# Transformer layer with modulated norms, differential and stick-breaking attention, squared-ReLU feed-forward

A Trainium2 kernel in Tile, and a series of changes to it. Each change is traced through the code, then its result is given.

The kernel handles 1024 prompt rows and 64 sample rows as nine row blocks in three column groups (`GRP`). `split` turns an fp32 operand into a high part and a remainder, and TensorE adds their products in PSUM. The first modulation rows, the first projections and the normalized blocks `xn` are prepared first. Then a list of `Diff`, `Stick` and `Sample` steps runs, in which one step's `apply` is merged with the next step's `score` while `Filler` feeds in pending projections. Slots per tag (`BUFS`) and two PSUM banks for each of four tags bound what is live, and the tracked reads and writes of tiles order the engines and DMAs.

## The inputs

The reference program's inputs, by name, type and shape:

~~~text
x_prompt: float32 [1, 1024, 1024]
x_sample: float32 [1, 64, 1024]
c_prompt: float32 [1, 1024]
c_sample: float32 [1, 1024]
cache_diff_k: float32 [1, 1, 1024, 4, 128]
cache_diff_v: float32 [1, 1, 1024, 4, 128]
cache_sb_k: float32 [1, 1, 1024, 8, 64]
cache_sb_v: float32 [1, 1, 1024, 8, 64]
w_ada: float32 [1, 1024, 6144]
b_ada: float32 [1, 6144]
g_pre_mix: float32 [1, 1024]
g_post_mix: float32 [1, 1024]
w_in: float32 [1, 1024, 3072]
lambda_q1: float32 [1, 64]
lambda_k1: float32 [1, 64]
lambda_q2: float32 [1, 64]
lambda_k2: float32 [1, 64]
diff_subln_g: float32 [1, 128]
w_out: float32 [1, 1024, 1024]
g_pre_ffn: float32 [1, 1024]
g_post_ffn: float32 [1, 1024]
w_up: float32 [1, 1024, 4096]
w_down: float32 [1, 4096, 1024]
~~~

## The kernel

This version passes the check below. Parts that the changes do not touch are left out, as marked.

~~~python
from contextlib import ExitStack
from itertools import chain
import numpy as np
import concourse.bass as bass
import concourse.tile as tile
from concourse import mybir
from concourse.masks import make_identity
F32 = mybir.dt.float32
F32R = mybir.dt.float32r
BF16 = mybir.dt.bfloat16
AF = mybir.ActivationFunctionType
ALU = mybir.AluOpType
P = 128
D = 1024
KT = D // P
TP = 1024
TS = 64
PAST = 1024
DFF = 4096
EPS = 1e-6
LAM_INIT = 0.2
BIG = 1e30
GRP = ((0, 384), (384, 384), (768, 320))
NTT = 9
def fr(ap):
    return ap.bitcast(F32)
def build(tc, I, O):
    nc = tc.nc
    ctx = ExitStack()
    sb = ctx.enter_context(tc.tile_pool(name="sb", bufs=1))
    pp = ctx.enter_context(tc.tile_pool(name="pp", bufs=2, space=bass.MemoryType.PSUM))
    dr = ctx.enter_context(tc.tile_pool(name="dr", bufs=1, space=bass.MemoryType.DRAM))
    at = tc.tile_pool(name="at", bufs=1)
    atp = at.__enter__()
    BUFS = dict(h=5, hs=1, w=6, raw=3, qk=10, v=2, s=11)
    def big(name, tag, shape, dt=F32R):
        return sb.tile(shape, dt, tag=tag, name=name, bufs=BUFS[tag])
    def small(shape, name, tag, dt=F32, bufs=2):
        return sb.tile(shape, dt, tag=tag, name=name, bufs=bufs)
    def brief(shape, name, tag, dt=F32, bufs=2):
        return atp.tile(shape, dt, tag=tag, name=name, bufs=bufs)
    def bank(name, tag):
        return pp.tile([P, 512], F32, tag=tag, name=name)
    load = nc.sync.dma_start
    mm = nc.tensor.matmul
    def split(src, hi, lo, eh=None, el=None):
        (eh or nc.scalar.copy)(hi, src)
        (el or nc.vector).tensor_tensor(lo, src, fr(hi), ALU.subtract)
    def halves(name, n=2):
        return [big(f"{name}_{i}", "s", [P, 512], F32) for i in range(n)]
    ident = sb.tile([P, P], F32, name="ident")
    make_identity(nc, ident)
    mhalf = sb.tile([P, 1], F32, name="mhalf")
    nc.vector.memset(mhalf, -0.5)
    zero = brief([P, P], "zero", "od", bufs=1)
    nc.vector.memset(zero, 0.0)
    def rstd(ss, rows, name, add=EPS, inv=1.0 / D):
        r = small([P, 1], name, "rs", bufs=4)
        nc.gpsimd.tensor_scalar(r[:rows], ss, inv, add, ALU.mult, ALU.add)
        nc.gpsimd.tensor_tensor(r[:rows], r[:rows], mhalf[:rows], ALU.pow)
        return r
    def sumsq(srcs, rows, name, scratch):
        ss = small([P, 2], name, "ss", bufs=4)
        for i, (a, jk) in enumerate(zip(srcs, scratch)):
            nc.scalar.activation(jk[:rows, : a.shape[-1]], a, AF.Square, accum_out=ss[:rows, i : i + 1])
        if len(srcs) == 2:
            nc.gpsimd.tensor_tensor(ss[:rows, 0:1], ss[:rows, 0:1], ss[:rows, 1:2], ALU.add)
        return ss[:rows, 0:1]
    x_p = I["x_prompt"].rearrange("b t d -> (b t) d")
    x_s = I["x_sample"].rearrange("b t d -> (b t) d")
    def x_rows(m):
        return (x_p[m * P : (m + 1) * P, :], P) if m < 8 else (x_s, TS)
    def load_halves(tiles, src, rows):
        for i, t in enumerate(tiles):
            load(t[:rows], src[:, 512 * i : 512 * i + 512])
    def pair(name, g):
        return [big(f"{name}{c}{g}", *(("hs", [P, KT, 320]) if (c, g) == ("l", 2) else ("h", [P, KT, 384]))) for c in "hl"]
    def group_tiles(name):
        return [pair(name, g) for g in range(3)]
    def load_halves(tiles, src, rows):
        for i, t in enumerate(tiles):
            load(t[:rows], src[:, 512 * i : 512 * i + 512])
    def load_x(m):
        src, rows = x_rows(m)
        x = big(f"x{m}", "qk" if m < 8 else "v", [P, 1024], F32)
        load(x[:rows], src)
        return [x[:, :512], x[:, 512:]]
# ... lines 88 to 90 left out
    w_ada = I["w_ada"][0].rearrange("(k p) n -> p k n", p=P)
    eh = [big(f"ae{i}", "h", [P, 3, 4, 256], F32) for i in range(2)]
    ada_raws = {}
    def ada_raw(q, part, half):
        n = 4 * q + 2 * part + half
        if n < 10:
            raw = big(f"ar{q}{part}{half}", "qk", [P, 4, 256], F32)
        else:
            raw = eh[(n - 10) // 3][:, (n - 10) % 3]
        c0 = D * part + 256 * q
        load(raw, w_ada[:, 4 * half : 4 * half + 4, c0 : c0 + 256])
        ada_raws[c0, half] = raw
    for half in range(2):
        ada_raw(0, 0, half)
    cs = brief([49, P], "cs", "mx", bufs=1)
    sel = sb.tile([P, 2], F32, name="sel")
# ... lines 107 to 109 left out
    )] + [lambda: load(sel, I["sel"])]
    xn = []
    for m in range(3):
        xn.append(halves(f"x{m}"))
        for i in range(2):
            load(xn[m][i], x_p[m * P : (m + 1) * P, 512 * i : 512 * i + 512])
            few.pop(0)()
    def norm_inplace(xs, m):
        rows = x_rows(m)[1]
        jk = [small([P, 512], f"jk{m}{i}", "ah") for i in range(2)]
        r = rstd(sumsq([x[:rows] for x in xs], rows, f"ssa{m}", jk), rows, f"rsa{m}")
        for x in xs:
            nc.vector.tensor_scalar(x[:rows], x[:rows], r[:rows], None, ALU.mult)
    def rows_T(x, rows, name, tag="tr"):
        ps = bank(f"pt{name}", tag)
        for i in range(4):
            nc.tensor.transpose(ps[:, i * P : i * P + rows], x[:rows, i * P : (i + 1) * P], ident[:rows, :rows])
        return ps.rearrange("p (k c) -> p k c", k=4)[:, :, :rows]
# ... lines 128 to 130 left out
    sc = sb.tile([P, KT, 32], F32, name="sc")
    nc.gpsimd.memset(sc, 0.0)
    sg = sb.tile([P, KT, 2], F32, name="sg")
    nc.scalar.activation(sg, cv, AF.Sigmoid)
    nc.vector.tensor_tensor(sc[:, :, 0:2], sg, cv, ALU.mult)
    colT = sb.tile([P, 24], F32, name="colT")
    colE = brief([P, 24], "colE", "ms", bufs=1)
    gsub = sb.tile([P, 1], F32, name="gsub")
    def few_columns():
        ps = bank("pcol", "pj")
        nc.tensor.transpose(ps[:, :49], cs, ident[:49, :49])
        nc.vector.tensor_copy(colE, ps[:, 24:48])
        nc.vector.tensor_copy(colT, ps[:, :24])
        nc.vector.tensor_scalar(gsub, ps[:, 48:49], 1.0 - LAM_INIT, None, ALU.mult)
    gD = dr.tile([2, 2, D], F32, name="gD")
    def ada_rows(c0, name, ps=None, between=()):
        if ps is None:
            ps = bank("pa" + name, "pj")[:, :256]
        for q in range(2):
            raw = ada_raws.get((c0, q))
            if raw is None:
                raw = big(f"ar{name}{q}", "raw", [P, 4, 256], F32)
                load(raw, w_ada[:, 4 * q : 4 * q + 4, c0 : c0 + 256])
            if q == 1 and between:
                between.pop()()
            for i in range(4):
                mm(ps[32 * i : 32 * i + 32], lhsT=sc[:, 4 * q + i, :], rhs=raw[:, i, :], start=(q == 0), stop=(q == 1), skip_group_check=True)
            yield 0.5
        return ps
    def sum_to_columns(R, n, name):
        ps = bank(name, "pj")
        for i in range(n):
            mm(ps[:, 2 * i : 2 * i + 2], lhsT=R[:, i * P : (i + 1) * P], rhs=sel, start=True, stop=True)
        return ps[:, 0 : 2 * n].rearrange("p (k j) -> p k j", j=2)
    def modulation(first, cols, name):
        A, B = (sb.tile([P, KT, 2], F32, name=x + name) for x in "AB")
        def gen():
            for q in range(4):
                ks = slice(2 * q, 2 * q + 2)
                for part in range(2):
                    nm = f"{name}{q}{part}"
                    c0 = first + D * part + 256 * q
                    ps = yield from ada_rows(c0, nm)
                    R = big("R" + nm, "s", [P, 512], F32)[:, :256]
                    nc.vector.tensor_copy(R, ps)
                    v = sum_to_columns(R, 2, "pc" + nm)
                    col = lambda c: cols[:, c : c + 2].unsqueeze(2).broadcast_to([P, 2, 2])
                    o = (B, A)[part][:, ks, :]
                    nc.vector.tensor_tensor(o, v, col(8 + (c0 - first) // P), ALU.add)
                    if part:
                        nc.vector.scalar_tensor_tensor(o, o, 1.0, col(2 * q), ALU.add, ALU.mult)
                    yield None
        return A, B, gen()
    def gate_rows(first, gpost, name, slot, tags):
        for q in range(4):
            cols = slice(256 * q, 256 * q + 256)
            ps = yield from ada_rows(first + 256 * q, f"{name}{q}")
            R, G = (sb.tile([P, 512], F32, tag=t, name=f"{x}{name}{q}", bufs=BUFS.get(t, 2)) for x, t in zip("RG", tags))
            for i, a in enumerate((I["b_ada"][0, first + 256 * q : first + 256 * q + 256], gpost[0, cols])):
                load(G[0:2, 256 * i : 256 * i + 256], a.partition_broadcast(2))
            nc.vector.tensor_copy(R[:, :256], ps)
            ps = bank(f"pg{name}{q}", "pj")
            mm(ps[0:2, :256], lhsT=sel, rhs=R[:, :256], start=True, stop=True)
            r = R[0:2, 256:]
            nc.vector.tensor_tensor(r, ps[0:2, :256], G[0:2, :256], ALU.add)
            nc.vector.tensor_tensor(r, r, G[0:2, 256:], ALU.mult)
            load(gD[slot, :, cols], r)
            yield 0.5
            yield None
    def gate(name, slot, tag):
        GG = big("G" + name, tag, [P, 2, 1024], F32)
        for j, rows in ((0, P), (1, TS)):
            load(GG[:rows, j], gD[slot, j].partition_broadcast(rows))
        return GG
    def split_T(x, half, dst, m, rows):
        g, off = m // 3, (m % 3) * P
        ks = slice(4 * half, 4 * half + 4)
        hi, lo = (a[:, ks, off : off + rows] for a in dst[g])
        split(x[:, :, :rows], hi, lo)
        if m == 8:
            nc.vector.tensor_tensor(dst[g][0][:, ks, 320:384], x[:, :, :rows], fr(hi), ALU.subtract)
    def modulated(ps, half, m, A, B, dst, name):
        rows, j = x_rows(m)[1], int(m == 8)
        xt = small([P, 512], f"xt{name}{half}", "al").rearrange("p (k c) -> p k c", k=4)
        for i in range(4):
            k = 4 * half + i
            o, a, b = xt[:, i, :rows], A[:, k, j : j + 1], B[:, k, j : j + 1]
            if i % 2 == 0:
                nc.vector.tensor_scalar(o, ps[:, i], a, b, ALU.mult, ALU.add)
            else:
                nc.scalar.activation(o, ps[:, i], AF.Identity, bias=b, scale=a)
        split_T(xt, half, dst, m, rows)
    def modulated_T(xn, m, A, B, dst, name):
        for half in range(2):
            modulated(rows_T(xn[half], x_rows(m)[1], f"{name}{half}"), half, m, A, B, dst, name)
    def drain(gen):
        for _ in gen:
            pass
    w_in = I["w_in"][0].rearrange("(k p) n -> p k n", p=P)
    def weights(src, shape, name, tags=("w", "w"), el=None):
        raw = big(name + "r", "raw", shape, F32)
        hi, lo = big(name + "h", tags[0], shape), big(name + "l", tags[1], shape)
        load(raw, src)
        split(raw, hi, lo, el=el or nc.gpsimd)
        return hi, lo
    def dense_T(ps, w, act, g, ks=range(KT)):
        n = GRP[g][1]
        (wh, wl), (hh, hl) = w, act[g]
        for k in ks:
            mm(ps[:, :n], lhsT=wh[:, k, :], rhs=hh[:, k, :n], start=(k == 0), stop=False)
            mm(ps[:, :n], lhsT=wh[:, k, :], rhs=hl[:, k, :n], start=False, stop=False)
            mm(ps[:, :n], lhsT=wl[:, k, :], rhs=hh[:, k, :n], start=False, stop=(k == 7))
            yield 3 * n / 2400
    def unit_cols(u):
        return (u * P, 512 + u * P, 1024 + u * P) if u < 4 else tuple(1536 + 512 * i + (u - 4) * P for i in range(3))
    def proj_weights(u, i):
        c = unit_cols(u)[i]
        return weights(w_in[:, :, c : c + P], [P, KT, P], f"w{'qkv'[i]}{u}", el=nc.vector if u == 0 else None)
    PW = {}
    hT = group_tiles("h1")
    A1, B1 = (sb.tile([P, KT, 2], F32, name=n) for n in ("A1", "B1"))
    def columns(ps, q):
        R = big(f"Rm{q}", "s", [P, 512], F32)
        nc.vector.tensor_copy(R, ps)
        v = sum_to_columns(R, 4, f"pcm{q}")
        col = lambda c: colE[:, c + 2 * q : c + 2 * q + 2].unsqueeze(2).broadcast_to([P, 2, 2])
        a, b = A1[:, 2 * q : 2 * q + 2, :], B1[:, 2 * q : 2 * q + 2, :]
        nc.vector.tensor_tensor(a, v[:, 2:4], col(16), ALU.add)
        nc.vector.tensor_tensor(b, v[:, 0:2], col(8), ALU.add)
        nc.vector.scalar_tensor_tensor(a, a, 1.0, col(0), ALU.add, ALU.mult)
    def block_T(g, k, tag):
        ps = bank(f"px{g}{k}", tag)
        for m in range(3 * g, 3 * g + 3):
            rows, off = x_rows(m)[1], (m % 3) * P
            nc.tensor.transpose(ps[:, off : off + rows], xn[m][k // 4][:rows, (k % 4) * P : (k % 4 + 1) * P], ident[:rows, :rows])
        return ps
    def block_mod(ps, g, k, el=None, on_act=False):
        n = GRP[g][1]
        xt = small([P, 512], f"xt{g}{k}", "al")
        for j, c in ((0, slice(0, min(n, TP - GRP[g][0]))), (1, slice(256, 320)))[: 1 + (g == 2)]:
            a, b = A1[:, k, j : j + 1], B1[:, k, j : j + 1]
            if on_act and j == 0:
                nc.scalar.activation(xt[:, c], ps[:, c], AF.Identity, bias=b, scale=a)
            else:
                nc.vector.tensor_scalar(xt[:, c], ps[:, c], a, b, ALU.mult, ALU.add)
        hi, lo = (t[:, k, :n] for t in hT[g])
        split(xt[:, :n], hi, lo, el=el)
        if g == 2:
            nc.vector.tensor_tensor(hT[g][0][:, k, 320:384], xt[:, 256:320], fr(hi[:, 256:320]), ALU.subtract)
    for m in range(3):
        norm_inplace(xn[m], m)
    PS = [bank(f"p0{i}", tag) for i, tag in enumerate(("tr", "qk", "pv"))]
    px = {}
    def first(k):
        for i in range(3):
            drain(dense_T(PS[i], PW[0, i], hT, 0, (k,)))
    few_columns()
    w0 = [big(f"w{i}0r", "raw", [P, KT, P], F32) for i in range(3)]
    for i in range(3):
        PW[0, i] = big(f"w{i}0h", "w", [P, KT, P]), big(f"w{i}0l", "w", [P, KT, P])
    def first_weights(half, up=False):
        ks = slice(4 * half, 4 * half + 4)
        for i in range(3):
            c = unit_cols(0)[i]
            if up:
                load(w0[i][:, ks], w_in[:, ks, c : c + P])
                continue
            split(w0[i][:, ks], *(t[:, ks] for t in PW[0, i]), el=nc.vector)
    for q in range(4):
        for part, half in ((0, 0), (0, 1), (1, 0), (1, 1)):
            if q + part:
                ada_raw(q, part, half)
        if q < 2:
            first_weights(q, True)
    pend = []
    for q in range(4):
        if q < 2:
            first_weights(q)
        for k in (2 * q, 2 * q + 1):
            px[k] = block_T(0, k, ("tr", "qk", "pv")[k % 3])
        ps = bank(f"pam{q}", "pj")
        for part in range(2):
            drain(ada_rows(D * part + 256 * q, f"m{q}{part}", ps[:, 256 * part : 256 * part + 256], pend))
        def work(ps=ps, q=q):
            columns(ps, q)
            for k in (2 * q, 2 * q + 1):
                block_mod(px[k], 0, k, None, k % 2 == 1)
        pend.append(work)
        if q == 3:
            pend.pop()()
        elif q >= 1:
            first(2 * q - 2)
            first(2 * q - 1)
    for k in range(4, KT):
        first(k)
    xn += [load_x(m) for m in range(3, NTT)]
    lam4 = small([P, 4, 64], "lam4", "ah")
    for i, n in enumerate(("lambda_q1", "lambda_k1", "lambda_q2", "lambda_k2")):
        load(lam4[:, i, :], I[n][0].partition_broadcast(P))
    nlam = sb.tile([P, 1], F32, name="nlam")
    lsum = sb.tile([P, 2], F32, name="lsum")
    for i in range(2):
        nc.vector.tensor_tensor(lam4[:, 2 * i, :], lam4[:, 2 * i, :], lam4[:, 2 * i + 1, :], ALU.mult)
        nc.scalar.activation(lam4[:, 2 * i + 1, :], lam4[:, 2 * i, :], AF.Copy, accum_out=lsum[:, i : i + 1])
    nc.scalar.activation(lsum, lsum, AF.Exp)
    nc.vector.tensor_tensor(nlam, lsum[:, 1:2], lsum[:, 0:1], ALU.subtract)
    nc.vector.tensor_scalar(nlam, nlam, -LAM_INIT, None, ALU.add)
    sgn = sb.tile([P, 1], F32, name="sgn")
    nc.vector.memset(sgn, 1.0)
    nc.vector.tensor_copy(sgn[64:128], nlam[64:128])
    mixD = dr.tile([KT, P, TP + TS], F32, name="mixD")
    xD = dr.tile([NTT, P, D], F32, name="xD")
    smD = dr.tile([8, P, 2, TS], F32, name="smD")
    smV = dr.tile([8, TS, P], F32, name="smV")
    bd = atp.tile([P, 2, P], F32R, name="bd")
    for i in range(2):
        nc.scalar.copy(bd[:, i, :], zero)
    QZ = [sb.tile([P, 2 * P], F32R, name=f"qz{m}") for m in range(2)]
# ... lines 349 to 351 left out
    def pad_queries(u, m, t):
        r = slice(64 * m, 64 * m + 64)
        nc.gpsimd.tensor_copy(QZ[m][r], fr(U[u]["Q"][m][r, P * t : P * t + 2 * P]))
    def family(u):
        return (0, u * P) if u < 4 else (1, (u - 4) * P)
# ... lines 357 to 360 left out
    def natural(f, u, g, out, name):
        fam, uc = family(u)
        c0, n = GRP[g]
        nt = 3 if g < 2 else 2
        pt = bank("pn" + name, "pv")
        for i in range(nt):
            nc.tensor.transpose(pt[:, i * P : (i + 1) * P], f[:, i * P : (i + 1) * P], ident)
# ... lines 368 to 377 left out
    U = [dict() for _ in range(8)]
    vlast = sb.tile([P, 1], F32, name="vlast")
    def proj_q(u, g, wq):
        c0, n = GRP[g]
        qs = -0.125 if u < 4 else 0.125
        if g == 0:
            U[u]["Q"] = [big(f"Q{u}{m}", "qk", [P, TP]) for m in range(2)]
        Q = U[u]["Q"]
        if u + g:
# ... lines 387 to 391 left out
        for m in range(2):
            r, o = slice(64 * m, 64 * m + 64), slice(64 - 64 * m, 128 - 64 * m)
            nc.scalar.mul(Q[m][r, c0 : c0 + w], ps[r, :w], qs)
            nc.vector.scalar_tensor_tensor(Q[m][o, c0 : c0 + w], ps[r, :w], qs, fr(Q[m][r, c0 : c0 + w]), ALU.mult, ALU.subtract)
        if g == 2:
            qsm = brief([P, TS], f"qsm{u}", "ms", bufs=1)
            nc.scalar.mul(qsm, ps[:, 256:320], qs)
            load(smD[u, :, 0, :], qsm)
    def proj_k(u, g, wk):
        c0, n = GRP[g]
        if g == 0:
            U[u]["Kd"] = [big(f"K{u}{m}", "qk", [P, TP]) for m in range(2)]
            U[u]["Kl"] = big(f"Kl{u}", "qk", [P, TP])
        Kd, Kl = U[u]["Kd"], U[u]["Kl"]
        if u + g:
# ... lines 407 to 410 left out
        w = min(n, TP - c0)
        cols = slice(c0, c0 + w)
        kf = small([P, 384], f"kf{u}{g}", "kf", bufs=2)
        nc.scalar.copy(kf[:, :n], ps[:, :n])
        for m in range(2):
            r, o = slice(64 * m, 64 * m + 64), slice(64 - 64 * m, 128 - 64 * m)
            nc.scalar.copy(Kd[m][r, cols], ps[r, :w])
            nc.scalar.copy(Kd[m][o, cols], ps[r, :w])
            nc.vector.tensor_tensor(Kl[r, cols], ps[r, :w], fr(Kd[m][r, cols]), ALU.subtract)
        if g == 2:
            load(smD[u, :, 1, :], kf[:, 256:320])
        natural(kf, u, g, kout, f"k{u}{g}")
        yield 0.33
    def proj_v(u, g, wv):
        c0, n = GRP[g]
        if g == 0:
            U[u]["V"] = big(f"V{u}", "v", [P, 8, 2, P])
        V = U[u]["V"]
        if u + g:
            ps = bank(f"pv{u}{g}", "pj")
            yield from dense_T(ps, wv, hT, g)
        else:
# ... lines 433 to 436 left out
        if u >= 4:
            df = small([P, 384], f"df{u}{g}", "kf", bufs=2)
            if g == 0:
                nc.gpsimd.tensor_copy(df[:, 0:1], vf[:, 0:1])
            else:
                nc.gpsimd.tensor_tensor(df[:, 0:1], vf[:, 0:1], vlast, ALU.subtract)
            nc.gpsimd.tensor_tensor(df[:, 1:w], vf[:, 1:w], vf[:, 0 : w - 1], ALU.subtract)
            if g < 2:
                nc.gpsimd.tensor_copy(vlast, vf[:, w - 1 : w])
        ptv, o = natural(vf, u, g, vout, f"v{u}{g}")
        if g == 2:
            load(smV[u], o[:TS, 2])
        ms = slice(3 * g, min(3 * g + 3, 8))
        if u >= 4:
            yield 0.33
# ... lines 452 to 457 left out
            h_, l_ = V[:, ms, 0, :], V[:, ms, 1, :]
        else:
            q4 = V.rearrange("p m a (b d) -> p m (a b) d", b=2)
            h_, l_ = q4[:, ms, 0::3, :], q4[:, ms, 1:3, :]
            src = src.rearrange("p t (a d) -> p t a d", a=2)
        split(src, h_, l_)
        yield 0.33
    def proj(u, g):
        for i, f in enumerate((proj_q, proj_k, proj_v)):
            if (u, i) not in PW:
                PW[u, i] = proj_weights(u, i)
            for n, c in enumerate(f(u, g, PW[u, i])):
                yield c
                if u == 0 and g == 1:
                    n += (0, 8, 17)[i]
                    if n >= 5 and (n - 5) % 2 == 0 and (n - 5) // 2 < KT:
                        k = (n - 5) // 2
                        block_mod(block_T(2, k, "tr"), 2, k, nc.gpsimd, k % 2 == 1)
                        yield 0.4
            if g == 2 and u < 7:
                PW[u + 1, i] = proj_weights(u + 1, i)
    def ready_1():
        for m in range(3, 6):
            norm_inplace(xn[m], m)
        for k in range(KT):
            block_mod(block_T(1, k, "tr"), 1, k, nc.gpsimd, k % 2 == 1)
    def qk(u, m, t, c0, w, name):
        S = U[u]
        ps = bank(name, "qk")
        qt = slice(P * t, P * t + P)
        mm(ps[:, :w], lhsT=S["Q"][m][:, qt], rhs=S["Kd"][m][:, c0 : c0 + w], start=True, stop=False)
        mm(ps[:, :w], lhsT=QZ[m][:, (t % 2) * P : (t % 2 + 1) * P], rhs=S["Kl"][:, c0 : c0 + w], start=False, stop=True)
        return ps[:, :w]
    def chunks(W):
        return [(c, min(512, W - c)) for c in range(0, W, 512)]
    def transposed(srcs, name, kr=P):
        pt = bank("pt" + name, "tr")
        for i, a in enumerate(srcs):
            nc.tensor.transpose(pt[:kr, i * P : (i + 1) * P], a, ident)
        n = len(srcs) * P
        ah, al = (small([P, 512], f"{x}{name}", x, F32R, bufs=2) for x in ("ah", "al"))
        split(pt[:kr, :n], ah[:kr, :n], al[:kr, :n])
        return ah, al
    def apply_rows(po, parts, values):
        n = sum(len(p[0]) for p in parts)
        done = 0
        pend = []
        def times(ah, al, blocks, kr):
            nonlocal done
            for i in range(len(blocks)):
                v = values(done)
                mm(po[:, 0:256], lhsT=ah[:kr, i * P : (i + 1) * P], rhs=v.rearrange("p a d -> p (a d)"), start=(done == 0), stop=False, skip_group_check=True)
                mm(po[:, 0:P], lhsT=al[:kr, i * P : (i + 1) * P], rhs=v[:, 0, :], start=False, stop=(done == n - 1), skip_group_check=True)
                done += 1
# ... lines 512 to 524 left out
    def exp_rows(e, mn, l):
        for i, a in enumerate(e):
            nc.scalar.activation(a, a, AF.Exp, bias=mn, scale=-1.0, accum_out=l[:, i : i + 1])
        for i in range(1, len(e)):
            nc.vector.tensor_tensor(l[:, 0:1], l[:, 0:1], l[:, i : i + 1], ALU.add)
    def to_mix(od, rows, mx, name):
        pt = bank(f"pm{name}", "pv")
        nc.tensor.transpose(pt[:, :rows], od[:rows], ident[:rows, :rows])
        nc.scalar.activation(mx, pt[:, :rows], AF.Copy, scale=gsub)
    mixes = {}
    class Diff:
        def __init__(self, u, t):
            self.u, self.t, self.name = u, t, f"{u}_{t}"
            self.cost = 0.33 * (t + 1) + 0.8 * (1 + t // 4) + 0.1
        def ready(self):
            if self.t % 2 == 0:
                for m in range(2):
                    pad_queries(self.u, m, self.t)
        def score(self):
            u, t = self.u, self.t
            if t == 0:
                tables[u] = big(f"T{u}", "raw", [P, 1024], F32)
                load(tables[u], I["dist"][u])
            T = tables[u]
            ch = chunks(P * (t + 1))
            self.e, self.l = [], []
            for m in range(2):
# ... lines 552 to 554 left out
                for c, (c0, w) in enumerate(ch):
                    ps = qk(u, m, t, c0, w, f"pz{self.name}{m}{c}")
                    o = 896 - P * t + c0
                    nc.vector.tensor_tensor_reduce(
# ... lines 559 to 569 left out
        def apply(self):
            u, t = self.u, self.t
            V = U[u]["V"]
# ... lines 573 to 576 left out
                def pre(e0=e0, e1=e1):
                    nc.vector.scalar_tensor_tensor(e0, e1, self.cf, e0, ALU.mult, ALU.add)
# ... lines 579 to 589 left out
        def finish(self):
            u, t = self.u, self.t
            if t % 2 == 0:
                mixes[u] = brief([P, 256], f"mx{self.name}", "mx", bufs=1)
            mx = mixes[u]
            to_mix(self.od, P, mx[:, (t % 2) * P : (t % 2 + 1) * P], self.name)
            if t % 2 == 1:
                load(mixD[u, :, (t - 1) * P : (t + 1) * P], mx)
    def stick(s, kp):
        n = len(s)
        for c in reversed(range(n)):
            w = s[c].shape[-1]
            k = kp[c][:, (1 if c == 0 else 0) : w][:, ::-1]
            nc.vector.tensor_tensor_scan(k, k, k, 1.0 if c == n - 1 else kp[c + 1][:, 0:1], ALU.mult, ALU.bypass)
            nc.vector.tensor_tensor(s[c][:, : w - 1], s[c][:, : w - 1], kp[c][:, 1:w], ALU.mult)
            if c < n - 1:
                nc.gpsimd.tensor_tensor(s[c][:, w - 1 : w], s[c][:, w - 1 : w], kp[c + 1][:, 0:1], ALU.mult)
    def taken(s, kp):
        n = len(s)
        for c in reversed(range(n)):
            k, d = kp[c][:, ::-1], s[c][:, ::-1]
            nc.vector.tensor_tensor_scan(d, k, d, 0.0 if c == n - 1 else s[c + 1][:, 0:1], ALU.mult, ALU.add)
    def earlier(s, kp, n):
        for a, f in ((s, 0.0), (kp, 1.0)):
            nc.gpsimd.affine_select(a, a, pattern=[[-1, n]], compare_op=ALU.is_gt, fill=f, base=0, channel_multiplier=1)
    class Stick:
        def __init__(self, u, q, hd):
            self.u, self.q, self.hd, self.name = u, q, hd, f"{u}_{q}{hd}"
            self.cost = 0.22 * (4 * q + 3) + 0.43 * (q + 1) + 0.1
        def ready(self):
            pad_queries(self.u, self.hd, 2 * self.q)
# ... lines 621 to 635 left out
        def apply(self):
            u, q, hd = self.u, self.q, self.hd
            r, o = slice(64 * hd, 64 * hd + 64), slice(64 - 64 * hd, 128 - 64 * hd)
            V = U[u]["V"]
            po = bank(f"po{self.name}", "pv")
            pend = []
            def times(jp, ah, al):
                for i in range(2):
                    j = 2 * jp + i
                    v = V[:, j, hd, :]
                    lone = j == 2 * q + 1
                    out = po[:, P:256] if lone else po[:, 0:256]
                    cc = slice(256, 384) if lone else slice(256 * i, 256 * i + 256)
                    mm(out, lhsT=v, rhs=ah[:, cc], start=(j == 0), stop=False, skip_group_check=True)
                    mm(out, lhsT=v, rhs=al[:, cc], start=False, stop=lone, skip_group_check=True)
# ... lines 651 to 670 left out
        def finish(self):
            pass
    ck = [I[n].rearrange("l b (t p) h d -> p (l b t) (h d)", p=P) for n in ("cache_diff_k", "cache_sb_k")]
    cvv = [I[n].rearrange("l b (t p) h d -> p (l b t) (h d)", p=P) for n in ("cache_diff_v", "cache_sb_v")]
    SCH = ((0, 512), (512, 512), (1024, 64))
    class Sample:
        def __init__(self, u):
            self.u, self.name, self.cost = u, f"S{u}", 6.3
        def ready(self):
            pass
        def cache(self):
# ... lines 682 to 707 left out
            V = []
# ... lines 709 to 713 left out
        def products(self, c):
            w = SCH[c][1]
            ps = bank(f"pz{self.name}{c}", "qk")
            h_, l_ = self.keys[c]
            mm(ps[:, :w], lhsT=bd[:, 0, :], rhs=h_, start=True, stop=False)
            mm(ps[:, :w], lhsT=bd[:, 0, :], rhs=l_, start=False, stop=False)
            mm(ps[:, :w], lhsT=bd[:, 1, :], rhs=h_, start=False, stop=True)
            return ps[:, :w]
        def row(self, n):
            return halves(f"{n}{self.u}") + [brief([P, TS], f"{n}t{self.u}", "stl", bufs=2)]
        def score(self):
            u = self.u
            yield from self.cache()
            if u < 4:
                T = self.row("Ts")
# ... lines 729 to 742 left out
            else:
# ... lines 744 to 749 left out
                for hd in range(2):
                    r = slice(64 * hd, 64 * hd + 64)
                    earlier(s[2][r], kp[2][r], TS)
                stick(s, kp)
            self.s = s
        def apply(self):
            u, s = self.u, self.s
            po = bank(f"po{self.name}", "pv")
            parts = [([s[c][:, i * P : (i + 1) * P] for i in range(4)], P, f"{self.name}{c}", None) for c in range(2)]
            yield from apply_rows(po, parts + [([s[2]], TS, f"{self.name}2", None)], self.V)
            o2 = brief([P, 256], f"so2{u}", "so2", bufs=1)
            od = brief([P, P], f"sod{u}", "od", bufs=1)
            if u < 4:
# ... lines 763 to 767 left out
                r = rstd(sumsq([od[:TS]], TS, f"sss{u}", [o3]), TS, f"srs{u}", inv=1.0 / P)
                nc.gpsimd.tensor_scalar(od[:TS], od[:TS], r[:TS], None, ALU.mult)
            else:
                nc.scalar.copy(o2, po[:, 0:256])
                for hd in range(2):
                    r = slice(64 * hd, 64 * hd + 64)
                    nc.vector.tensor_tensor(od[r, 0:64], o2[r, 64 * hd : 64 * hd + 64], o2[r, 128 + 64 * hd : 192 + 64 * hd], ALU.add)
            self.od = od
        def finish(self):
            u = self.u
            ms = brief([P, TS], f"ms{u}", "ms", bufs=1)
            if u < 4:
                to_mix(self.od, TS, ms, self.name)
            else:
                pt = bank(f"pm{self.name}", "tr")
                nc.tensor.transpose(pt[:64, :P], self.od[:, 0:64], ident)
                nc.scalar.copy(ms[0:64], pt[0:64, 0:64])
                nc.scalar.copy(ms[64:128], pt[0:64, 64:128])
            load(mixD[u, :, TP:], ms)
    class Filler:
        def __init__(self):
            self.todo, self.debt = [], 0.0
        def add(self, gen, cost, name=None):
            self.todo.append([gen, cost, name])
        def left(self):
            return sum(x[1] for x in self.todo)
        def spend(self, c):
            self.debt += c
            while self.debt > 0 and self.todo:
                x = next(self.todo[0][0], None)
                if x is None:
                    self.todo.pop(0)
                else:
                    self.todo[0][1] -= x
                    self.debt -= x
            if not self.todo:
                self.debt = 0.0
        def cost_to(self, name):
            c = 0.0
            for x in self.todo:
                c += x[1]
                if x[2] == name:
                    return c
            return 0.0
        def until(self, name):
            while any(x[2] == name for x in self.todo):
                drain(self.todo.pop(0)[0])
                self.debt = 0.0
    def merge(a, b):
        a, b = iter(a), iter(b)
        while True:
            x, y = next(a, None), next(b, None)
            if x is None and y is None:
                return
            yield (x or 0.0) + (y or 0.0)
    A2, B2, mod2 = modulation(3 * D, colT, "m2")
    fill = Filler()
    sections = []
    for u in range(4):
        sections.append([Diff(u, t) for t in range(8)])
    for u in range(4, 8):
        sections.append([Stick(u, q, hd) for q in range(4) for hd in range(2)])
    for u in range(7):
        if u != 3:
            sections[u + 1].insert((1,1,2,2,1,1,2)[u], Sample(u))
    sections[3].append(Sample(3))
    sections[7].insert(8, Sample(7))
    steps = [st for sec in sections for st in sec]
    need = []
    for u in range(8):
        sec = [st for st in sections[u] if not isinstance(st, Sample)]
        for st, g in zip((sec[0], sec[2], sec[6]), range(3)):
            need.append((steps.index(st), (u, g)))
    cost = [st.cost for st in steps]
    drain(proj(0, 0))
    ready_1()
    for m in range(6, 9):
        norm_inplace(xn[m], m)
    rows = chain(gate_rows(2 * D, I["g_post_mix"], "r1", 0, ("s", "s")), mod2)
    rows2 = gate_rows(5 * D, I["g_post_ffn"], "r2", 1, ("s", "s"))
    def some(rows, n):
        for c in rows:
            if c is None:
                n -= 1
                if n == 0:
                    return
            else:
                yield c
    for u in range(8):
        for g in range(3):
            if u + g:
                fill.add(proj(u, g), 12, (u, g))
            if u > 1 and g < 2:
                fill.add(some(rows, 1), 1)
    steps[0].ready()
    drain(steps[0].score())
    prev = None
    for j, st in enumerate(steps):
        nxt = steps[j + 1] if j + 1 < len(steps) else None
        for i, mark in need:
            if i == j + 1:
                fill.until(mark)
        ratio = max([fill.cost_to(mark) / sum(cost[j : i - 1]) for i, mark in need if i > j + 1 and sum(cost[j : i - 1]) > 0] + [0.0])
        if nxt is not None:
            nxt.ready()
        for c in merge(st.apply(), nxt.score() if nxt is not None else ()):
            fill.spend(c * ratio)
        if prev is not None:
            prev.finish()
        prev = st
    for x in fill.todo:
        drain(x[0])
    prev.finish()
    wo = []
    w_out = I["w_out"][0].rearrange("(k p) n -> p k n", p=P)
    for k in range(KT):
        wo.append(weights(w_out[:, k, :], [P, 1024], f"wo{k}", ("w", "w") if k < 3 else ("qk", "qk"), el=nc.gpsimd))
    mT = group_tiles("m")
    for g, (c0, n) in enumerate(GRP):
        hi, lo = mT[g]
        for k in range(KT):
            st = big(f"mst{g}{k}", "s", [P, 512], F32)
            load(st[:, :n], mixD[k, :, c0 : c0 + n])
            split(st[:, :n], hi[:, k, :n], lo[:, k, :n])
            if g == 2:
                nc.vector.tensor_tensor(hi[:, k, 320:384], st[:, 256:320], fr(hi[:, k, 256:320]), ALU.subtract)
    GG1 = gate("g1", 0, "v")
    h2 = [None] * 3
    pend = []
    def tail_T(m, xn):
        g = m // 3
        if h2[g] is None:
            h2[g] = pair("h2", g)
        modulated_T(xn, m, A2, B2, h2, f"b{m}")
    for m in range(NTT):
        g, off = m // 3, (m % 3) * P
        hi, lo = mT[g]
        src, rows = x_rows(m)
        x = halves(f"xr{m}")
        load_halves(x, src, rows)
        pss = []
        for i in range(2):
            ps = bank(f"py{m}{i}", "qk" if i else "pv")
            cols = slice(512 * i, 512 * i + 512)
            for k in range(KT):
                wh, wl = wo[k]
                mm(ps, lhsT=hi[:, k, off : off + P], rhs=wh[:, cols], start=(k == 0), stop=False)
                mm(ps, lhsT=hi[:, k, off : off + P], rhs=wl[:, cols], start=False, stop=(m == 8 and k == 7))
                if m < 8:
                    mm(ps, lhsT=lo[:, k, off : off + P], rhs=wh[:, cols], start=False, stop=(k == 7))
            pss.append(ps)
        if pend:
            tail_T(*pend.pop())
        if m == 8:
# ... lines 922 to 925 left out
            pss = ysm
        xn = halves(f"xn{m}")
        jk = [small([P, 512], f"jk{m}{i}", "ah") for i in range(2)]
        for i in range(2):
            nc.vector.tensor_tensor(xn[i][:rows], pss[i][:rows], GG1[:rows, int(m == 8), 512 * i : 512 * i + 512], ALU.mult)
        r = rstd(sumsq([p[:rows] for p in pss], rows, f"sso{m}", jk), rows, f"rso{m}")
        for i in range(2):
            nc.vector.scalar_tensor_tensor(x[i][:rows], xn[i][:rows], r[:rows], x[i][:rows], ALU.mult, ALU.add)
            load(xD[m, :rows, 512 * i : 512 * i + 512], x[i][:rows])
        r = rstd(sumsq([a[:rows] for a in x], rows, f"ssb{m}", jk), rows, f"rsb{m}")
        for i in range(2):
            nc.scalar.activation(xn[i][:rows], x[i][:rows], AF.Copy, scale=r[:rows])
        pend.append((m, xn))
    w_up = I["w_up"][0].rearrange("(k p) n -> p k n", p=P)
    w_dn = I["w_down"][0].rearrange("(j p) n -> p j n", p=P)
    at.__exit__(None, None, None)
    ffp = ctx.enter_context(tc.tile_pool(name="ff", bufs=1))
    acc = [big(f"acc{m}", "qk", [P, 1024], F32) for m in range(NTT)]
    NB = DFF // 256
    def up_tiles(b):
        hid = []
        for g in range(3):
            if g == 2:
                a = big(f"r{b}{g}", "v", [P, 2, 2, 384])
                rh, rl = [a[:, 0, 0], a[:, 0, 1]], [a[:, 1, 0], a[:, 1, 1]]
            else:
                rh = [big(f"rh{b}{g}{i}", "s", [P, 384]) for i in range(2)]
                if g == 0:
                    rl = [big(f"rl{b}{g}{i}", "s", [P, 384]) for i in range(2)]
                else:
                    rl = [small([P, 384], f"rl{b}{g}{i}", ("ah", "al")[i], F32R) for i in range(2)]
            hid.append((rh, rl))
        return hid
    def split_weights(src, shape, name, pool, tag, bufs, el):
        raw = big(name + "r", "raw", shape, F32)
        hi, lo = (pool.tile(shape, F32R, tag=tag, name=name + x, bufs=bufs) for x in "hl")
        load(raw, src)
        split(raw, hi, lo, el=el)
        return hi, lo
    def up_weights(b, i):
        pool, tag, bufs = (sb, "w", BUFS["w"]) if i else (ffp, "w2", 2)
        return split_weights(w_up[:, :, (2 * b + i) * P : (2 * b + i + 1) * P], [P, KT, P], f"wu{b}{i}", pool, tag, bufs, nc.vector)
    def down_weights(b, i, spare=False):
        pool, tag, bufs = (ffp, "w2", 2) if spare else (sb, "w", BUFS["w"])
        return split_weights(w_dn[:, 2 * b + i, :], [P, 1024], f"wd{b}{i}", pool, tag, bufs, nc.vector if i else nc.gpsimd)
    def up(b, i, g, wu, hid):
        n = GRP[g][1]
        rh, rl = hid[g]
        ps = bank(f"pu{b}{g}{i}", "pj")
        drain(dense_T(ps, wu, h2, g))
        sq = small([P, 384], f"sq{b}{g}{i}", "kf")
        nc.scalar.activation(sq[:, :n], ps[:, :n], AF.Relu)
        nc.vector.tensor_tensor(sq[:, :n], sq[:, :n], sq[:, :n], ALU.mult)
        split(sq[:, :n], rh[i][:, :n], rl[i][:, :n])
        if g == 2:
            nc.vector.tensor_tensor(rh[i][:, 320:384], sq[:, 256:320], fr(rh[i][:, 256:320]), ALU.subtract)
# ... lines 982 to 1007 left out
        def half(i, ps):
            a = acc[m][:, 512 * i : 512 * i + 512]
            if m == 8:
                nc.scalar.copy(ps[:TS], a[64:128])
                nc.vector.tensor_tensor(a[:TS], a[:TS], ps[:TS], ALU.add)
            nc.scalar.activation(ps[:rows], a[:rows], AF.Square, accum_out=ss[:rows, i : i + 1])
            cols = slice(512 * i, 512 * i + 512)
            nc.vector.tensor_tensor(y[:rows, cols], a[:rows], G[:rows, cols], ALU.mult)
        down(b, m, blocks, half)
        def finish():
            nc.gpsimd.tensor_tensor(ss[:rows, 0:1], ss[:rows, 0:1], ss[:rows, 1:2], ALU.add)
            r = rstd(ss[:rows, 0:1], rows, f"rsf{m}")
            out = y_p[m * P : (m + 1) * P, :] if m < 8 else y_s
            for i in range(2):
                cols = slice(512 * i, 512 * i + 512)
                nc.vector.scalar_tensor_tensor(y[:rows, cols], y[:rows, cols], r[:rows], x[:rows, cols], ALU.mult, ALU.add)
                load(out[:, cols], y[:rows, cols])
# ... lines 1025 to 1056 left out
_INS = [
# ... lines 1058 to 1061 left out
_OUTS = [
# ... lines 1063 to 1081 left out
def kernel(**inputs):
# ... lines 1083 to 1088 left out
    for name, a in given.items():
        arrays[f"in_{name}"] = a
        I[name] = nc.dram_tensor(f"in_{name}", a.shape, mybir.dt.from_np(a.dtype), kind="ExternalInput").ap()
    for name, shape in _OUTS:
        O[name] = nc.dram_tensor(f"out_{name}", shape, F32, kind="ExternalOutput").ap()
# ... lines 1094 to 1098 left out
~~~

## The check

Each version is built for the chip and then run in the instruction-level simulator with its race detector on. The run must end, and the outputs must be finite and agree with the reference within bounds. A version can fail by a data race (a PSUM bank conflict among them), a semaphore race, a deadlock, NaN or inf, wrong values, a read of memory that it has not written, or a refusal by the build. The simulator fills memory that was never written with NaN and refuses most reads of bytes that still belong to an earlier tile. Tile gives a tile its slot at its first write; tiles of one tag take their slots in the order in which the code first writes them, while other ready work may be reordered; a deadlock over slots is found when the kernel is built.

## Change 1, to the kernel above

~~~diff
--- before.py
+++ after.py
@@ -886,11 +886,11 @@
     for g, (c0, n) in enumerate(GRP):
         hi, lo = mT[g]
         for k in range(KT):
-            st = big(f"mst{g}{k}", "s", [P, 512], F32)
-            load(st[:, :n], mixD[k, :, c0 : c0 + n])
-            split(st[:, :n], hi[:, k, :n], lo[:, k, :n])
+            load(fr(lo[:, k, :n]), mixD[k, :, c0 : c0 + n])
+        for k in (slice(0, 4), slice(4, 7), slice(7, 8)):
+            split(fr(lo[:, k, :n]), hi[:, k, :n], lo[:, k, :n])
             if g == 2:
-                nc.vector.tensor_tensor(hi[:, k, 320:384], st[:, 256:320], fr(hi[:, k, 256:320]), ALU.subtract)
+                nc.gpsimd.tensor_copy(hi[:, k, 320:384], fr(lo[:, k, 256:320]))
     GG1 = gate("g1", 0, "v")
     h2 = [None] * 3
     pend = []
~~~

The mixD load now goes straight into lo, which is split in place over three k slices, and hi[:, k, 320:384] is copied from lo on GpSimd. Two things are to be checked: whether each scalar copy into hi reads lo before the in-place subtraction overwrites it, and whether hi[:, k, 320:384] receives the finished remainder that the m == 8 matmuls read.

`split` issues `nc.scalar.copy(hi, src)` and then a VectorE `tensor_tensor(lo, src, fr(hi), ALU.subtract)`. Here `src` is `fr(lo[:, k, :n])`, so both instructions read the loaded bytes. The subtraction reads the `hi` that the copy writes and overwrites what the copy reads, and both tracked dependencies hold it until the copy has completed. Each result lands on its own input element, and the Trainium skill's VectorE page gives fp32 `tensor_tensor` one element per cycle, so no unread element is lost. The slices cover k = 0–3, 4–6 and 7, each behind its loads, and those loads have F32 on both sides.

For g == 2, n is 320, so the subtraction fills `lo[:, k, 256:320]`. The GpSimd copy reads exactly these columns and is ordered after that write. Columns 320:384 of `hi` lie outside `:n`, so `split` never touches them. At m == 8, `off` is 256, and `hi[:, k, off : off + P]` delivers 64 high columns followed by 64 finished remainders.

Verdict: it passes the check.

Result: the version passed the check.

## Change 2, to the kernel above

~~~diff
--- before.py
+++ after.py
@@ -831,7 +831,7 @@
         if u != 3:
             sections[u + 1].insert((1,1,2,2,1,1,2)[u], Sample(u))
     sections[3].append(Sample(3))
-    sections[7].insert(8, Sample(7))
+    sections[7].insert(7, Sample(7))
     steps = [st for sec in sections for st in sec]
     need = []
     for u in range(8):
~~~

Sample(7) moves one place earlier in sections[7], from before its last Stick to before its last two. Two things are to be checked: whether smD[7] and smV[7] are written by proj(7, 2) before Sample(7) reads them, and whether the s slots cover Sample(7) next to a Stick step with q = 3.

At the changed line `sections[7]` holds nine steps, since Sample(6) was inserted at 2. Index 7 puts Sample(7) between Stick(7, 2, 1) and Stick(7, 3, 0). `need` pairs (7, 2) with `sec[6]`, Stick(7, 3, 0), so `fill.until(mark)` forces proj(7, 2) one pass after Sample(7)'s `score` was merged. On that earlier pass `sum(cost[j : i - 1])` has the single term 0.22·11 + 0.43·3 + 0.1 = 3.81, so the pacing leaves the rest of proj(7, 2) to be spent within the pass. `proj_v` comes last, and `load(smV[u], o[:TS, 2])` follows the eight `k` steps of its `dense_T`. `score` opens with `yield from self.cache()`, where V is built. The read of `smV[7]` is traced before its write, and the tracked dependency then makes the write wait for the read.

For the s slots, only one neighbour has q = 3, and no slot count can put that write first. Sample(7) takes its [TS, P] values from DRAM never written, which the simulator fills with NaN.

Verdict: it produces NaN or inf.

Result: the version produced NaN or inf.

~~~text
NonfiniteError: smV_489 has 8192 nan elements, 100%
~~~

## Change 3, to the kernel above

~~~diff
--- before.py
+++ after.py
@@ -297,6 +297,8 @@
                 continue
             split(w0[i][:, ks], *(t[:, ks] for t in PW[0, i]), el=nc.vector)
     for q in range(4):
+        if q == 3:
+            xn += [load_x(m) for m in range(3, 6)]
         for part, half in ((0, 0), (0, 1), (1, 0), (1, 1)):
             if q + part:
                 ada_raw(q, part, half)
@@ -321,9 +323,14 @@
         elif q >= 1:
             first(2 * q - 2)
             first(2 * q - 1)
-    for k in range(4, KT):
-        first(k)
-    xn += [load_x(m) for m in range(3, NTT)]
+        if q == 2:
+            for m in range(3, 6):
+                norm_inplace(xn[m], m)
+    xn += [load_x(m) for m in range(6, NTT)]
+    for k in range(KT):
+        if k < 4:
+            first(4 + k)
+        block_mod(block_T(1, k, ("tr", "qk", "pv")[k % 3]), 1, k, nc.gpsimd, k % 2 == 1)
     lam4 = small([P, 4, 64], "lam4", "ah")
     for i, n in enumerate(("lambda_q1", "lambda_k1", "lambda_q2", "lambda_k2")):
         load(lam4[:, i, :], I[n][0].partition_broadcast(P))
@@ -476,11 +483,6 @@
                         yield 0.4
             if g == 2 and u < 7:
                 PW[u + 1, i] = proj_weights(u + 1, i)
-    def ready_1():
-        for m in range(3, 6):
-            norm_inplace(xn[m], m)
-        for k in range(KT):
-            block_mod(block_T(1, k, "tr"), 1, k, nc.gpsimd, k % 2 == 1)
     def qk(u, m, t, c0, w, name):
         S = U[u]
         ps = bank(name, "qk")
@@ -840,7 +842,6 @@
             need.append((steps.index(st), (u, g)))
     cost = [st.cost for st in steps]
     drain(proj(0, 0))
-    ready_1()
     for m in range(6, 9):
         norm_inplace(xn[m], m)
     rows = chain(gate_rows(2 * D, I["g_post_mix"], "r1", 0, ("s", "s")), mod2)
~~~

Blocks 3 to 5 are loaded at q == 3 and normalized after q == 2 of the next loop, and block_T and block_mod for group 1 join the first(k) loop, replacing ready_1. Two things are to be checked: whether the early load_x tiles obtain qk slots that ada_rows releases, and whether block_T finds free tr, qk and pv banks while PS accumulates.

`ada_raw` puts n = 0 to 9 in the ten `qk` slots and n = 10 to 15 in `eh`. The tiles for blocks 3 to 5 come next in that tag and need three releases. The tiles n = 0, 1 and 2 are read by `ada_rows` at q = 0, whose inputs were all loaded before the q == 3 branch, so nothing waits in a circle. Blocks 6 and 7 need two more, such as those of n = 3 and 4. With five `load_x` tiles, two of Q0, two of K0 and Kl0, the tag holds ten. `xn` grows by 3 to 5, then 6 to 8, so each index names its block.

Tags `tr`, `qk` and `pv` have two banks each, and `PS` keeps one of each. The last group 0 banks are read by `block_mod` when `pend.pop()()` runs at q == 3, before the new loop. There each `block_T` bank is read by `block_mod` in the same iteration, and its tag returns at k + 3. By the Trainium skill's PSUM page a starting matmul clears bits of its own bank only, so `PS` keeps accumulating through `first(4 + k)`.

Verdict: it passes the check.

Result: the version passed the check.
